# A change to a kernel

A Trainium2 kernel in raw Bass. Each change is traced through the code before it is run; then its result is given, and at the end why.

## The inputs

From the reference program:

~~~python
D_MODEL = 1024
BATCH = 1
SEQ = 256
DEPTH = 2
HEAD_DIM = 64
MLA_HEADS = 6
MLA_NOPE = 64
MLA_ROPE = 32
MLA_V = 64
MLA_Q_RANK = 256
MLA_KV_RANK = 128
ROPE_THETA = 10000.0
MLA_Q_BLOCK = 128
MOBA_HEADS = 6
MOBA_BLOCK = 256
MOBA_TOPK = 3
MOBA_Q_CHUNK = 32
DIL_PATTERNS = ((128, 1), (512, 4), (2048, 16))
DIL_GROUP_HEADS = 4
DIL_HEADS = DIL_GROUP_HEADS * len(DIL_PATTERNS)
N_ALIBI = DIL_HEADS + MOBA_HEADS
N_BRANCHES = 3
D_FF = 2816
NORM_EPS = 1e-6
NEG_INF = -1e30
MLA_IN = MLA_Q_RANK + MLA_KV_RANK + MLA_ROPE
MOBA_IN = 3 * MOBA_HEADS * HEAD_DIM
DIL_IN = 3 * DIL_HEADS * HEAD_DIM
GATE_IN = N_BRANCHES * D_MODEL
IN_COLS = MLA_IN + MOBA_IN + DIL_IN + GATE_IN
MLA_OUT = MLA_HEADS * MLA_V
MOBA_OUT = MOBA_HEADS * HEAD_DIM
DIL_OUT = DIL_GROUP_HEADS * HEAD_DIM
CHUNK = 64
Q_BLOCK = 128
LN_EPS = 1e-5
DEEPNORM_ALPHA = (2 * DEPTH) ** 0.25
DEEPNORM_BETA = (8 * DEPTH) ** -0.25
FFN_RES = 0.5
H_A = 8
HD_A = 64
ROT_A = HD_A // 4
ROPE_THETA_2 = 500000.0
H_B = 16
def setup_inputs(seed=0):
    out = dict(first_inputs(seed))
    for name, value in second_inputs(seed + 1).items():
        if name != "x":
            out[name + "_2"] = value
    return out
def setup_inputs(seed=0):
    import zlib
    import numpy as np
    out = dict(_drawn_inputs(seed))
    spreads = {}
    factors = {'ffn1_norm': 8.0,
     'mix_norm': 8.0,
     'q_norm': 8.0,
     'kv_norm': 8.0,
     'ffn2_norm': 8.0,
     'final_norm': 19.848,
     'gate_bias_2': 8.0,
     'diff_lambda_2': 6.29,
     'diff_subln_g_2': 33.563,
     'ssm_conv_b_2': 8.0,
     'ssm_A_log_2': 28.864,
     'ssm_D_2': 29.92,
     'ssm_norm_g_2': 26.24}
    for name, (base, spread) in spreads.items():
        noise = np.random.default_rng([zlib.crc32(name.encode()), seed]).standard_normal(out[name].shape)
        drawn = base * np.exp(spread * noise) if base else spread * noise
        out[name] = jnp.asarray(drawn.astype(out[name].dtype))
    for name, factor in factors.items():
        out[name] = (out[name] * factor).astype(out[name].dtype)
    return out
~~~

## The kernel

This version passes the check below. Parts that the changes do not touch are left out, as marked.

~~~python
import math
from collections import deque
from contextlib import ExitStack
import numpy as np
import concourse.bass as bass
from concourse import mybir
F32 = mybir.dt.float32
F32R = mybir.dt.float32r
ACT = mybir.ActivationFunctionType
ALU = mybir.AluOpType
AX_X = mybir.AxisListType.X
D = 1024
# ... lines 13 to 15 left out
PIECE = 1024
# ... lines 17 to 21 left out
QA, KA, VA, ZB, XBC, DTB, QC, KC, VC, GP = (0, 1024, 2048, 3072, 4096, 5632, 5648, 6672, 7696, 8720)
ALPHA = 4.0 ** 0.25
SLOPES = [2.0 ** (-8.0 * i / 18) for i in range(1, 19)]
def plan():
    pieces = []
    def gemm(key, idx, nk, ranges):
        width = sum(c1 - c0 for _, c0, c1 in ranges)
        per = PIECE // width
        for k in range(0, nk, per):
            pieces.append((key, width, [(idx, kt, ranges) for kt in range(k, min(nk, k + per))]))
# ... lines 32 to 66 left out
        for key, at in (("z", ZB), ("qa", QA), ("ka", KA), ("va", VA), ("qc", QC), ("kc", KC), ("vc", VC)):
# ... lines 68 to 83 left out
    out, at = [], 0
# ... lines 85 to 97 left out
    for i, (key, width, kts) in enumerate(plan()):
# ... lines 99 to 141 left out
class Signals:
# ... lines 143 to 148 left out
    def mark(self, kind, *key, by=1):
        self.n[kind] += by
        assert not self.sure or self.value[(kind, key)] == self.n[kind]
        self.value[(kind, key)] = self.n[kind]
        return self.sems[kind], by
    def at(self, kind, *key):
        return self.sems[kind], self.value[(kind, key)] if self.sure else 0
    def last(self, kind):
        return self.sems[kind], self.n[kind]
class Lane:
    def __init__(self, e):
        self.e, self.seen = e, {}
    def wait_ge(self, sem, v):
        if self.seen.get(sem.name, 0) < v:
            self.seen[sem.name] = v
            self.e.wait_ge(sem, v)
# ... lines 165 to 170 left out
class Ring:
    def __init__(self, bufs):
        self.free = deque((b, ()) for b in bufs)
    def get(self):
        return self.free.popleft()
    def put(self, buf, *events):
        self.free.append((buf, events))
class Halves:
    def __init__(self, name, hi, lo, nk, both=None):
        self.name, self.H, self.L, self.both, self.gen = name, hi, lo, both, 0
        self.ready = [[None, None] for _ in range(nk)]
        self.free = ()
# ... lines 183 to 186 left out
class Job:
    def __init__(self, xt, nk, outs, free):
        self.xt, self.H, self.L, self.nk, self.outs, self.free = xt, xt.H, xt.L, nk, outs, free
SLACK = 64
# ... lines 191 to 197 stand in the diff
    return 0, 0
PLACES = [place(key) for key, _, _ in plan()]
def upper(m, i):
    at = PLACES[i][0]
    return m["whi"][i % NHL][:, at:at + PIECE]
def lower(m, i):
    at = PLACES[i][1]
    return m["wlo"][i % NHL][:, at:at + PIECE]
def memory(nc, ctx):
    m = {}
    def sbuf(name, shape, dt=F32, scope=ctx):
        m[name] = scope.enter_context(nc.sbuf_tensor(name, shape, dt))
        return m[name]
    def lined(name, scope=ctx):
        rest = (at_line - nc.sbuf_base) % LINE // 32 * 32
        if rest:
            scope.enter_context(nc.sbuf_tensor(name + "_rest", [128, rest // 4], F32))
    def halves(name, nk, scope=ctx):
        lined(name, scope)
        m[name] = Halves(name, sbuf(name + "_hi", [128, nk, 256], F32R, scope),
                         sbuf(name + "_lo", [128, nk, 256], F32R, scope), nk)
    def many(name, n, shape, dt=F32, scope=ctx):
        m[name] = [sbuf(f"{name}{i}", shape, dt, scope) for i in range(n)]
    m["ps"] = [ctx.enter_context(nc.psum_tensor(f"ps{i}", [128, 512], F32)) for i in range(8)]
# ... lines 222 to 233 left out
    both = sbuf("xT_both", [128, 2, 8, 256], F32R)
# ... lines 235 to 240 left out
    with ExitStack() as b1:
        sbuf("rope1", [128, 2, 64], F32, b1)
        sbuf("causal", [128, 384], F32, b1)
        sbuf("dist", [128, 4, 384], F32, b1)
        ffn("1")
        with ExitStack() as ph:
            sbuf("qk1", [128, 18, 256], F32, ph)
            sbuf("v1", [128, 2, 1152], F32, ph)
# ... lines 249 to 251 left out
            many("sm1_", 2, [128, 384], F32, ph)
            many("pr1_", 9, [128, 384], F32, ph)
            many("pt1_", 3, [128, 384], F32, ph)
            with ExitStack() as pm:
                sbuf("lat", [128, 2, 416], F32, pm)
                sbuf("q_mla", [128, 2, 576], F32, pm)
                sbuf("k_mla", [128, 2, 576], F32, pm)
                sbuf("v_mla", [128, 2, 384], F32, pm)
                halves("cq", 2, pm)
                halves("ckv", 1, pm)
                sbuf("rope_a", [128, 2, 96], F32, pm)
                sbuf("rope_b", [128, 2, 96], F32, pm)
                many("qkT", 2, [96, 512], F32, pm)
            sbuf("g1", [128, 2, 3072], F32, ph)
# ... lines 266 to 272 stand in the diff
        sbuf("oa", [128, 2, 1024], F32, ph)
        sbuf("ob", [128, 2, 1024], F32, ph)
        many("sm2_", 2, [128, 385], F32, ph)
        many("pr2_", 4, [128, 384], F32, ph)
        many("pt2_", 4, [128, 384], F32, ph)
        sbuf("rw", [128, 256], F32, ph)
        sbuf("g2", [128, 6144], F32, ph)
        with ExitStack() as reg2:
            sbuf("bc", [128, 4, 256], F32, reg2)
            sbuf("xd", [128, 2, 1024], F32, reg2)
            many("sums", 2, [128, 4, 256], F32, reg2)
            many("decay", 2, [128, 4, 384], F32, reg2)
# ... lines 285 to 291 stand in the diff
        halves("oT2", 8, ph)
    return m
class Order:
    def __init__(self, m):
# ... lines 296 to 298 left out
        self.main, self.aux = Ring(m["ps"][0:4]), Ring(m["ps"][4:8])
# ... lines 300 to 312 left out
    def do(self, *step):
        self.steps.append(step)
# ... lines 315 to 320 left out
    def col(self, name, l, n, at=0):
# ... lines 322 to 355 left out
    def take(self, key, j=0):
# ... lines 357 to 391 left out
    def rows(self, i, t, job, banks=(0, 1), terms=(0, 1, 2), last=2):
        self.do("rows", i, t, job, self.lo_of[i], [job.xt.ready[kt][t] for _, kt, _ in self.pieces[i][2]], banks, terms,
                last)
    def gemm(self, key, xt, nk, outs, free, mid=None, pre=None, post=None, half=None):
# ... lines 396 to 399 left out
        for _ in range(total - late):
# ... lines 401 to 446 left out
    def gemm_w(self, key, xt, nk, outs, free, step="columns"):
        job = Job(xt, nk, outs, free)
        seen = 0
        while seen < nk:
            i = self.take(key)
            self.do(step, i, job, self.lo_of[i], [tuple(job.xt.ready[kt]) for _, kt, _ in self.pieces[i][2]])
            seen += len(self.pieces[i][2])
            tok = ("mm", i, 1)
            self.done()
        return tok
    def to_T(self, *args):
        for _ in self.to_T_steps(*args):
            pass
    def to_T_steps(self, src, after, nk, xt, gain=None):
# ... lines 461 to 470 left out
    def turn(self, src, after, t, ks, xt, gain=None):
# ... lines 472 to 485 left out
        def f(t, halves, banks=None):
# ... lines 487 to 498 left out
        def f(t, halves, _=None):
# ... lines 500 to 515 left out
        xt = self.m["xT"]
# ... lines 517 to 564 left out
        for _ in range(self.early):
# ... lines 566 to 570 left out
    def ffn(self, key, l, then, in_psum=False):
# ... lines 572 to 575 left out
        xt = m["xT"]
# ... lines 577 to 598 left out
        banks, free = self.two()
# ... lines 600 to 602 left out
        toks = self.gemm((key, "up", l, 0), xt, 8, [[(b, 0, 512)] for b in banks], free, mid,
# ... lines 604 to 621 left out
        xt.free = (tok,)
        (b01, n01), (b23, n23) = self.two(), self.two()
        for _ in (0, 1):
            self.aux.free.append(self.main.free.popleft())
        banks = [b01, b23]
# ... lines 627 to 637 left out
        toks = self.gemm((key, "down", l), hT, 22, [[(b, 512 * n, 512 * n + 512) for n, b in enumerate(bs)]
# ... lines 639 to 647 left out
    def product_out(self, key, l, then, half, in_psum=False):
# ... lines 649 to 651 left out
        for n in (0, 1):
# ... lines 653 to 666 left out
            toks = self.gemm((key, l, n), self.m["xT"], 8, [[(b, 0, 512)] for b in banks], free, mid if n else None,
# ... lines 668 to 677 left out
    def qk(self, heads, after):
        banks = [self.aux.get() for _ in heads]
        self.do("qk", heads, after, banks)
        return [b for b, _ in banks]
    def scores(self, key, ps, scale, bias, bias_there, nm, den, sms, slope=1.0):
# ... lines 683 to 685 left out
        def exps(prs):
            p, p_free = prs.get()
# ... lines 688 to 692 left out
        ps, free = self.aux.get()
# ... lines 694 to 699 left out
        ps, free = self.aux.get()
# ... lines 701 to 707 left out
        ps, free = self.aux.get()
# ... lines 709 to 711 left out
        key = (oT.name, oT.gen, k)
# ... lines 713 to 715 left out
    def mixer1(self, l, then):
        self.stage += 1
        m, xt = self.m, self.m["xT"]
        qk, v1 = m["qk1"], m["v1"]
# ... lines 720 to 811 left out
        banks, free = self.two()
        toks = self.gemm(("mla", l), xt, 8, [[(b[:, 0:416], 0, 416)] for b in banks], free, self.between)
# ... lines 814 to 826 left out
        for j in (0, 1):
            banks, free = self.two()
            toks = self.gemm(("uq", l, j), m["cq"], 2, [[(b[:, 0:288], 0, 288)] for b in banks], free)
# ... lines 830 to 833 left out
        for j in (0, 1):
            ring = self.aux if j else self.main
            (b0, f0), (b1, f1) = ring.get(), ring.get()
            toks = self.gemm(("ukv", l, j), m["ckv"], 1, [[(b[:, 0:384], 0, 384)] for b in (b0, b1)], [f0, f1])
# ... lines 838 to 840 left out
        def mla_heads():
            ring = Ring(m["qkT"])
            turned, probs, pT, normed = {}, {}, {}, {}
            for s in range(6 + 5):
# ... lines 845 to 848 left out
                if s < 6:
                    ps, free = self.aux.get()
                    b, b_free = ring.get()
# ... lines 852 to 872 left out
        def v_chunk(j):
            banks, free = self.two()
            toks = self.gemm(("v1", l, j), xt, 8, [[(b[:, 0:384], 0, 384)] for b in banks], free)
# ... lines 876 to 893 left out
        for c in range(6):
            banks, free = self.two()
            toks = self.gemm(("g1", l, c), xt, 8, [[(b, 0, 512)] for b in banks], free)
# ... lines 897 to 901 left out
        xt.free = (toks[1],)
# ... lines 903 to 905 left out
    def branches(self, key, l, order, ots, G, gate, dst, dst_free, second, third, plus):
        xt = self.m["xT"]
        self.fibers.append(second)
        for i, (r, nk) in enumerate(order):
            for n in (0, 1):
# ... lines 911 to 923 left out
                toks = self.gemm((key, l, r, n), ots[i], nk, [[(b, 0, 512)] for b in banks], free,
# ... lines 925 to 938 left out
    def mixer2(self, l, then):
        self.stage += 1
        m, xt = self.m, self.m["xT"]
# ... lines 942 to 945 left out
        qka = m["g2"][:, 0:4096].rearrange("p (a b) -> p a b", a=16)
# ... lines 947 to 949 left out
        def v_chunk(name, n, dst, mid=None, pre=None):
            banks, free = self.two()
            toks = self.gemm((name, l, n), xt, 8, [[(b, 0, 512)] for b in banks], free, mid, pre=pre)
# ... lines 953 to 960 left out
        (dtp,), free = self.one()
        i = self.take(("dt", l))
        self.do("dt_rows", i, Job(xt, 8, [dtp], free), self.lo_of[i], [tuple(r) for r in xt.ready])
        tok = ("mm", i, 1)
# ... lines 965 to 984 left out
        def conv_out(ct, acc):
# ... lines 986 to 1018 left out
        for _ in (0, 1):
            self.main.free.append(self.aux.free.popleft())
        for c in (2, 0, 1):
            banks, free = self.two()
            outs = [banks[i // 2][:, 256 * (i % 2):256 * (i % 2) + 256] for i in range(4)]
            tok = self.gemm_w(("xbc", l, c), xt, 8, outs, free)
            self.chain.append(conv_tiles(c, banks, outs, tok))
        for n in (0, 1):
            banks, free = self.two()
            outs = [banks[i // 2][:, 256 * (i % 2):256 * (i % 2) + 256] for i in range(4)]
# ... lines 1029 to 1061 left out
        def ssd_scale(g, r):
            ps, free = self.aux.get()
            self.do("ssd_scale", l, g, ps, free, r)
            self.aux.put(ps, ("vec", "ob", l, g))
        def last_norm():
            self.do("ssd_add", l, 1)
            yield
            yield
            r = ssd_mean(1)
            yield
            yield
            ssd_scale(1, r)
            yield
        self.chain.append(ssd())
        rot = Ring(m["rot"])
        def rope_chunk(name, n, base):
            banks, free = self.two()
# ... lines 1079 to 1102 stand in the diff
        for n in (0, 1):
            rope_chunk("ka", n, 8)
        v_chunk("va", 1, va)
        self.drain()
        self.spawn(last_norm())
        fence2 = (("vec", "ob", l, 0), ("vec", "ob", l, 1), ("att", "ssd", l, 3))
        def heads_a():
            probs, w, pT, banks, r_of, scaling = {}, {}, {}, {}, {}, []
            for s in range(16 + 5):
                if 0 <= s - 1 < 16:
                    probs[s - 1] = probs[s - 1](prs)
                if scaling:
                    h, ps, r = scaling.pop()
# ... lines 1116 to 1127 left out
                    w[h] = p0
                if s < 16:
                    h = s // 2
                    if s % 2 == 0:
# ... lines 1132 to 1138 stand in the diff
                    h = (s - 5) // 2
                    v = [va[:, t, 128 * h:128 * h + 128] for t in (0, 1)]
                    ps = self.values(("a", l, h), pT[h], v, 128, pts,
                                     (("copy_v", "va", l, h // 4, 0), ("copy_a", "va", l, h // 4, 1)))
                    r = self.stat(2)
                    jb, j_free = sms.get()
                    self.do("oa_out", l, h, ps, self.stat(2), self.stat(2), r, jb, j_free, r_of[h])
                    sms.put(jb, ("sumsq", "oa", l, h))
                    scaling.append((h, ps, r))
                yield
        self.fibers.append(heads_a())
        qkc, vc = m["qkc"], m["vc"]
        def qkc_chunk(name, n, base):
            banks, free = self.two()
            outs = [banks[i // 2][:, 256 * (i % 2):256 * (i % 2) + 256] for i in range(4)]
            tok = self.gemm_w((name, l, n), xt, 8, outs, free)
            for j in (0, 1):
                hh = base + 4 * n + 2 * j
                there = ("copy_a" if j else "copy_v", "qkc", l, hh)
                self.do("bank_out", there, qkc[:, hh:hh + 2, :].rearrange("p a b -> p (a b)"), banks[j][:, :],
# ... lines 1159 to 1209 left out
        oT.free = fence2
# ... lines 1211 to 1213 left out
        for c in range(6):
# ... lines 1215 to 1217 left out
            toks = self.gemm(("g2", l, c), xt, 8, [[(b, 0, 512)] for b in banks], free)
# ... lines 1219 to 1231 left out
        xt.free = (toks[1],)
        def sigmoid(r, t):
# ... lines 1234 to 1245 left out
        second = self.to_T_steps([oa[:, t, :] for t in (0, 1)], (("vec", "oa", l, 7), ("vec", "gs", l)), 8, xt,
                                 gsub.broadcast_to([128, 8]))
# ... lines 1248 to 1257 left out
    def build(self):
# ... lines 1259 to 1266 left out
        first, other = enter(0, [("x0",), ("x0b",)], True)
# ... lines 1268 to 1273 left out
        first, other = enter(1, [("x1",)] * 2, True)
# ... lines 1275 to 1305 left out
def bc1(ap, n):
    return ap.unsqueeze(1).broadcast_to([ap.shape[0], n, ap.shape[1]])
# ... lines 1308 to 1314 left out
def sync_program(engine, sg, m, steps, dram):
    sp, e, at, mark = Lane(engine), engine, sg.at, sg.mark
    blocks = place_pieces()
    offs = [0]
    for _, used in blocks:
        offs.append(offs[-1] + 128 * used)
    x, wpack, cols, rows, vrows, ident_d, bias_d, msk_d, rope_d, scratch, out = dram
    def begin(part):
        rows = x[0, 128 * part:128 * part + 128, :]
        if part == 0:
            for half, sem in zip((0, 512), ("x0", "x0b")):
                e.dma_start(m["x"][0][:, half:half + 512], rows[:, half:half + 512]).then_inc(*mark(sem, by=16))
        else:
            e.dma_start(m["x"][1][:, :], rows).then_inc(*mark("x1", by=16))
    def load(b, freed):
# ... lines 1330 to 1333 left out
        first = 0
        if b == 2:
            first = PIECE
            e.dma_start(dst[:, 0:first], src[:, 0:first]).then_inc(*mark("w2a", by=16))
        e.dma_start(dst[:, first:used], src[:, first:used]).then_inc(*mark(f"w{b % NRAW}", b, by=16))
    def tables1():
        e.dma_start(m["rope1"][:, :, :], rope_d[:, :, 0:64]).then_inc(*mark("rope1", by=16))
        e.dma_start(m["causal"][:, :], bias_d[4]).then_inc(*mark("causal", by=16))
        e.dma_start(m["dist"][:, :, :], bias_d[0:4].rearrange("n p c -> p n c")).then_inc(*mark("dist", by=16))
    def tables2(fence):
# ... lines 1344 to 1350 stand in the diff
        e.dma_start(m["vr"][i][:, :], vrows[row:row + 1, :].broadcast_to([128, D])).then_inc(*mark(f"vr{i}", n, by=16))
    def rows_in(l, fence):
        sp.wait_ge(*at(*fence[0]))
        e.dma_start(m["rw"][:, :], rows[l:l + 1, :].broadcast_to([128, 256])).then_inc(*mark("rw", l, by=16))
        e.dma_start(m["decay"][0][:, 3, :], msk_d).then_inc(*mark("tri", l, by=16))
    def sums(l, q):
        e.dma_start(m["sums"][q % 2][:, :, :],
                    scratch[l, 4 * q:4 * q + 4, :].unsqueeze(0).broadcast_to([128, 4, 256])
                    ).then_inc(*mark(f"ar{q % 2}", l, q, by=16))
    def dt_sums(l, _):
        sp.wait_ge(*at("vec", "arow", l))
        e.dma_start(scratch[l], m["decay"][0][0:16, 2, 0:256]).then_inc(*mark("scr", l, by=16))
# ... lines 1363 to 1369 left out
    def store(t, n):
        sp.wait_ge(*at("xn", 12, t, n))
        e.dma_start(out[0, 128 * t:128 * t + 128, 512 * n:512 * n + 512], halves_of(m["x"][t])[n]
                    ).then_inc(*mark("out", t, n, by=16))
# ... lines 1374 to 1378 left out
def tensor_program(engine, sg, m, steps, *_):
    pe, e, at, mark = Lane(engine), engine, sg.at, sg.mark
    pieces, ident = plan(), m["ident"]
    def rows(i, t, job, lo_there, ready, banks, terms, last):
        _, w, kts = pieces[i]
# ... lines 1384 to 1400 left out
        _, w, kts = pieces[i]
# ... lines 1402 to 1418 left out
        _, w, kts = pieces[i]
# ... lines 1420 to 1424 left out
        for _, kt, _ in kts:
# ... lines 1426 to 1431 left out
    def transpose(out, in_):
        k = in_.shape[0]
        return e.transpose(out, in_, ident[0:k, 0:k])
    def warm(n):
        pe.wait_ge(*at("zeros"))
        z = m["xn"]
        for _ in range(n):
            made = e.matmul(m["ps"][3][:, 0:384], z[:, 0, 0:128], z[:, 0, 0:384], start=True, stop=True)
        made.then_inc(*mark("att", "warm", n))
    def to_T(key, src, after, ps, free, xt, k, nk, *_):
# ... lines 1442 to 1447 left out
        made.then_inc(*mark("tr", *key))
    def turn(key, src, after, ps, free, xt, k, t, *_):
# ... lines 1450 to 1453 left out
        made.then_inc(*mark("tr", *key))
    def turn_h(s, c, h, ps, free, _):
# ... lines 1456 to 1462 left out
        made.then_inc(*mark("tr", "h", s, c))
    def scale_row(s, row, rstd, ps, free, _):
# ... lines 1465 to 1471 left out
    def mla_turn(l, h, ps, free, *_):
        for f in free:
            pe.wait_ge(*at(*f))
        for n, src in enumerate((m["q_mla"], m["k_mla"])):
            for t in (0, 1):
                if n == 0:
                    pe.wait_ge(*at("vec", "qrope", l, h // 3, t))
                else:
                    pe.wait_ge(*at("copy_a", "ukv", l, h // 3, t))
# ... lines 1481 to 1496 stand in the diff
        pe.wait_ge(*at("act", "conv_silu", l, ct))
        for t in (0, 1):
            made = transpose(ps[:, 128 * t:128 * t + 128], acc[:, 128 * t:128 * t + 128])
        made.then_inc(*mark("tr", "conv", l, ct))
    def dt_turn(l, ps, free):
# ... lines 1502 to 1507 left out
        made.then_inc(*mark("tr", "dt", l))
    def qk(heads, after, banks):
        for f in after:
            pe.wait_ge(*at(*f))
        for _, free in banks:
            for f in free:
                pe.wait_ge(*at(*f))
        for (_, qT, kT), (ps, _) in zip(heads, banks):
            e.matmul(ps[:, 0:128], qT[:, 0:128], kT[:, 0:128], start=True, stop=True)
        for (key, qT, kT), (ps, _) in zip(heads, banks):
            e.matmul(ps[:, 128:384], qT[:, 128:256], kT[:, 0:256], start=True, stop=True
                     ).then_inc(*mark("att", "s", *key))
    def turn_probs(key, p, after, ps, free, *_):
# ... lines 1521 to 1525 left out
        made.then_inc(*mark("tr", "p", *key))
# ... lines 1527 to 1533 left out
    def values_T(key, heads, qs, v, ps, free, after, first=True, last=True):
        for f in (*free, *after):
            pe.wait_ge(*at(*f))
        for head in heads:
            pe.wait_ge(*at("pT", *head))
# ... lines 1539 to 1543 left out
    def cb(l, g, ps, free):
        for f in free:
            pe.wait_ge(*at(*f))
        for i in range(4):
            pe.wait_ge(*at("copy_a", "bc", l, i))
# ... lines 1549 to 1577 left out
    def ssd_scale(l, g, ps, free, r):
        for f in free:
            pe.wait_ge(*at(*f))
        pe.wait_ge(*at("rstd", "ob", l, g))
        for t in (0, 1):
            made = e.matmul(ps[:, 128 * t:128 * t + 128], r[:, t:t + 1].broadcast_to([128, 128]), m["ident"][:, :],
                            start=True, stop=True)
# ... lines 1585 to 1591 stand in the diff
    return m["decay"][1][0:16, 0:2, :].rearrange("p a b -> p (a b)").rearrange("p (n x) -> p n x", n=6)
def scalar_program(engine, sg, m, steps, dram):
    act, e, at, mark = Lane(engine), engine, sg.at, sg.mark
    def begin(part):
        if part == 0:
            ident_d, cols = dram[5], dram[2]
            e.dma_start(m["ident"][:, :], ident_d).then_inc(*mark("id", by=16))
            e.dma_start(m["cols"][:, :], cols).then_inc(*mark("col", by=16))
    def hi(i, b, out, raw):
# ... lines 1601 to 1603 left out
        e.activation(out, raw, ACT.Copy).then_inc(*mark("hi", i))
    def to_T(key, src, after, ps, free, xt, k, nk, gain, xfree):
        act.wait_ge(*at("tr", *key))
        for f in xfree:
            act.wait_ge(*at(*f))
        if gain is None:
            made = e.activation(xt.H[:, k:k + nk, :].rearrange("p a b -> p (a b)"), ps[:, 0:256 * nk], ACT.Copy)
# ... lines 1611 to 1615 left out
    def turn(key, src, after, ps, free, xt, k, t, gain, xfree):
        act.wait_ge(*at("tr", *key))
# ... lines 1618 to 1627 left out
    def turn_h(s, c, h, ps, free, hT):
        act.wait_ge(*at("tr", "h", s, c))
        e.activation(hT.H[:, 2 * c:2 * c + 2, :].rearrange("p a b -> p (a b)"), ps[:, :], ACT.Copy
                     ).then_inc(*mark("xhi", "h", s, c))
    def halve_o(key, src, there, xt, k, n, xfree):
# ... lines 1633 to 1635 left out
        e.activation(xt.H[:, k:k + n, :], src, ACT.Copy).then_inc(*mark("xhi", *key))
    def scale_row(s, row, rstd, ps, free, row_free):
# ... lines 1638 to 1640 left out
        e.activation(row[:, :], ps[:, 0:256], ACT.Copy).then_inc(*mark("copy_a", "row", s))
# ... lines 1642 to 1650 left out
    def halve_h(s, c, h, hT):
        act.wait_ge(*at("gated", s, c, 0))
        e.activation(hT.H[:, c + 1, :], h[:, 0, :], ACT.Copy).then_inc(*mark("xhi", "h", s, c))
# ... lines 1654 to 1678 left out
    def turn_probs(key, p, after, ps, free, q, q_free):
        act.wait_ge(*at("tr", "p", *key))
        for f in q_free:
            act.wait_ge(*at(*f))
        e.activation(q[:, :], ps[:, 0:384], ACT.Copy).then_inc(*mark("pT", *key))
    def latents(l, banks, toks, ss, ms, r, fence):
        lat = m["lat"]
        act.wait_ge(*at(*fence[0]))
        for t in (0, 1):
            act.wait_ge(*at(*toks[t]))
# ... lines 1689 to 1691 left out
    def bank_out(there, out, bank, after):
        if there[0] == "copy_a":
            for f in after:
                act.wait_ge(*at(*f))
            e.activation(out, bank, ACT.Copy).then_inc(*mark(*there))
    def uq_out(l, j, t, bank, tok):
        act.wait_ge(*at(*tok))
        e.activation(m["q_mla"][:, t, 288 * j:288 * j + 288], bank[:, 0:288], ACT.Copy
                     ).then_inc(*mark("copy_a", "uq", l, j, t))
    def ukv_out(l, j, t, bank, tok):
        act.wait_ge(*at(*tok))
        p3 = bank[:, 0:384].rearrange("p (h d) -> p h d", h=3)
        k3 = m["k_mla"][:, t, 288 * j:288 * j + 288].rearrange("p (h d) -> p h d", h=3)
        e.activation(k3[:, :, 0:64], p3[:, :, 0:64], ACT.Copy).then_inc(*mark("copy_a", "ukv", l, j, t))
    def mla_turn(l, h, ps, free, b, b_free):
        act.wait_ge(*at("tr", "mlaT", l, h))
        for f in b_free:
            act.wait_ge(*at(*f))
        e.activation(b[:, :], ps[0:96, :], ACT.Copy).then_inc(*mark("copy_a", "mlaT", l, h))
# ... lines 1711 to 1749 left out
    def bc_out(l, i, acc):
        act.wait_ge(*at("vec", "conv", l, 8 + i))
        e.activation(m["bc"][:, i, :], acc[:, :], ACT.Silu).then_inc(*mark("copy_a", "bc", l, i))
# ... lines 1753 to 1755 left out
    def conv_out(l, ct, acc, ps, free):
        act.wait_ge(*at("tr", "conv", l, ct))
        e.activation(m["xd"][:, :, 128 * ct:128 * ct + 128], ps[:, 0:256].rearrange("p (t c) -> p t c", t=2), ACT.Copy
                     ).then_inc(*mark("copy_a", "conv", l, ct))
        d = COLS[("ssm_D_2", l)] + ct
        e.activation(tiles8(m["ob"])[:, ct, :], acc[:, :], ACT.Copy, scale=m["cols"][:, d:d + 1]
# ... lines 1762 to 1770 left out
    def halve_b(key, l, k, oT, free, gain):
        act.wait_ge(*at("vec", "ob", l, k // 4))
        for f in free:
            act.wait_ge(*at(*f))
# ... lines 1775 to 1789 stand in the diff
        for f in free:
            act.wait_ge(*at(*f))
        for t in (0, 1):
            made = e.activation(jb[:, 128 * t:128 * t + 128], ps[:, 128 * t:128 * t + 128], ACT.Square,
                                scale=r0[:, t:t + 1], accum_out=ss[:, t:t + 1])
        made.then_inc(*mark("sumsq", "oa", l, h))
    def stick_scores(l, h, ps, z, z_free, w, w_free):
# ... lines 1797 to 1802 left out
    def sigmoid(l, r, t, g):
# ... lines 1804 to 1806 left out
    run(engine, steps, {
        "begin": begin, "hi": hi, "to_T": to_T, "turn": turn, "turn_h": turn_h, "mean_square": mean_square, "silu": silu, "gate_in": gate_in,
        "scale_row": scale_row, "halve_h": halve_h, "halve_o": halve_o,
        "exps": exps, "turn_probs": turn_probs, "latents": latents, "bank_out": bank_out, "uq_out": uq_out,
# ... lines 1811 to 1817 stand in the diff
    def step(made):
        made.then_inc(*mark("vec", "step", sg.n["vec"]))
        dve.wait_ge(*last("vec"))
    def begin(part):
        if part == 0:
            e.memset(m["xn"][:, 0, 0:384], 0.0).then_inc(*mark("zeros"))
    def lo(i, out, raw, hi, _):
        dve.wait_ge(*at("hi", i))
        e.tensor_tensor(out, raw, hi.bitcast(F32), sub).then_inc(*mark("lo", i))
    def to_T(key, src, after, ps, free, xt, k, nk, gain, xfree):
        dve.wait_ge(*at("xhi", *key))
        if gain is None:
            hi = xt.H[:, k:k + nk, :].rearrange("p a b -> p (a b)")
            made = e.tensor_tensor(xt.L[:, k:k + nk, :].rearrange("p a b -> p (a b)"), ps[:, 0:256 * nk],
                                   hi.bitcast(F32), sub)
        else:
            for j in range(nk):
                made = e.scalar_tensor_tensor(out=xt.L[:, k + j, :], in0=ps[:, 256 * j:256 * j + 256],
                                              scalar=gain[:, k + j:k + j + 1], in1=xt.H[:, k + j, :].bitcast(F32),
                                              op0=mul, op1=sub)
# ... lines 1838 to 1855 left out
    def mean_square(en, t, halves, rows, xn_free, ss, ms, r):
        dve.wait_ge(*at("sumsq", en, t))
        step(e.tensor_scalar(ms, ss[:, 0:1], ss[:, 1:2], 1.0 / D, add, mul))
        e.tensor_scalar(ms, ms, 1e-6, None, add).then_inc(*mark("msq", en, t))
# ... lines 1860 to 1870 left out
    def layernorm(en, t, banks, st, mv, ve, r, lg, tg, lb, tb):
# ... lines 1872 to 1874 left out
        e.tensor_scalar(ve, mv[:, 1:2], 1e-5, None, add).then_inc(*mark("msq", en, t))
        dve.wait_ge(*at(*tg))
        dve.wait_ge(*at(*tb))
        for n in (0, 1):
            e.scalar_tensor_tensor(out=banks[n][:, :], in0=banks[n][:, :], scalar=mv[:, 0:1], in1=halves_of(lg)[n],
                                   op0=sub, op1=mul).then_inc(*mark("vec", "centred", en, t, n))
            dve.wait_ge(*at("rstd", en, t))
            dve.wait_ge(*at("vec", "centred", en, t, n))
            e.scalar_tensor_tensor(out=halves_of(m["x"][t])[n], in0=banks[n][:, :], scalar=r, in1=halves_of(lb)[n],
                                   op0=mul, op1=add).then_inc(*mark("xn", en, t, n))
# ... lines 1885 to 1892 left out
    def gate_in(s, c, h, h_free, bank, tok, row):
        if row is not None:
# ... lines 1895 to 1897 left out
            dve.wait_ge(*at("copy_a", "row", s))
# ... lines 1899 to 1907 left out
    def halve_o(key, src, there, xt, k, n, xfree):
        dve.wait_ge(*at("xhi", *key))
        e.tensor_tensor(xt.L[:, k:k + n, :], src, xt.H[:, k:k + n, :].bitcast(F32), sub).then_inc(*mark("xlo", *key))
# ... lines 1911 to 1929 left out
        made = e.tensor_reduce(nm[:, 1:2], sm[:, 128:384], AX_X, amax, negate=True)
# ... lines 1931 to 1938 left out
        e.tensor_scalar(p[:, 128:384], p[:, 128:384], r[:, 1:2], None, mul).then_inc(*mark("vec", "norm", *key))
# ... lines 1940 to 1958 left out
        e.tensor_scalar(p[:, 128:384], p[:, 128:384], r[:, 1:2], None, mul).then_inc(*mark("vec", "norm", "di", l, h))
    def rope(dst, src, t, h, products, sums):
        cc, ss = m["rope1"][:, t, 0:32], m["rope1"][:, t, 32:64]
        a3 = m["rope_a"][:, t, 0:32 * h].rearrange("p (h d) -> p h d", h=h)
        b3 = m["rope_b"][:, t, 0:32 * h].rearrange("p (h d) -> p h d", h=h)
        dve.wait_ge(*at("rope1"))
        e.tensor_tensor(a3, src, bc1(cc, h), mul)
        e.tensor_tensor(b3, src, bc1(ss, h), mul).then_inc(*mark(*products))
        dve.wait_ge(*at(*products))
        e.tensor_tensor(dst[:, :, 0:16], a3[:, :, 0:16], b3[:, :, 16:32], sub)
        e.tensor_tensor(dst[:, :, 16:32], a3[:, :, 16:32], b3[:, :, 0:16], add).then_inc(*mark(*sums))
    def latents(l, banks, toks, ss, ms, r, fence):
        lat = m["lat"]
        for t in (0, 1):
# ... lines 1973 to 1979 left out
            e.tensor_copy(m["k_mla"][:, t, :].rearrange("p (h d) -> p h d", h=6)[:, :, 64:96],
                          bc1(lat[:, t, 384:416], 6)).then_inc(*mark("vec", "krope", l, t))
# ... lines 1982 to 1991 left out
    def uq_out(l, j, t, bank, tok):
        dst = m["q_mla"][:, t, 288 * j:288 * j + 288].rearrange("p (h d) -> p h d", h=3)[:, :, 64:96]
        src = bank[:, 0:288].rearrange("p (h d) -> p h d", h=3)[:, :, 64:96]
        dve.wait_ge(*at("copy_a", "uq", l, j, t))
        rope(dst, src, t, 3, ("copy_v", "uq", l, j, t), ("vec", "qrope", l, j, t))
    def ukv_out(l, j, t, bank, tok):
        dve.wait_ge(*at("copy_a", "ukv", l, j, t))
        p3 = bank[:, 0:384].rearrange("p (h d) -> p h d", h=3)
        v3 = m["v_mla"][:, t, 192 * j:192 * j + 192].rearrange("p (h d) -> p h d", h=3)
        e.tensor_copy(v3, p3[:, :, 64:128]).then_inc(*mark("copy_v", "ukv", l, j, t))
    def merge(key, l, i, n, t, a, g, bank, tok, gate, plus, free):
# ... lines 2003 to 2012 left out
        if i == 2:
            dve.wait_ge(*at("merge", key, l, i, n, t))
            dve.wait_ge(*at("merge_p", key, l, n, t))
            e.tensor_tensor(a, a, g, add).then_inc(*mark("vec", "merged", key, l, n, t))
    def scalars(l, nlam, gsub, aneg, sd, es, fence):
        d3 = m["sm2_"][0][:, 0:128].rearrange("p (a b) -> p a b", a=2)
# ... lines 2019 to 2022 left out
        e.tensor_reduce(sd, d3, AX_X, add).then_inc(*mark("vec", "lam_dot", l))
        lam_init = 0.8 - 0.6 * math.exp(-0.3 * l)
        dve.wait_ge(*at("act", "lam_e", l))
        e.tensor_scalar(nlam, es[:, 1:2], es[:, 0:1], -lam_init, sub, add).then_inc(*mark("vec", "nlam", l))
# ... lines 2027 to 2029 left out
        e.tensor_scalar(aneg[0:16, :], aneg[0:16, :], -1.0, None, mul).then_inc(*mark("vec", "an", l))
# ... lines 2031 to 2035 left out
    def dt_sums(l, aneg):
# ... lines 2037 to 2050 left out
        e.tensor_scalar(crow[:, 0, :], arow[:, 0:128], -1.0, None, mul).then_inc(*mark("vec", "crow0", l))
        e.tensor_scalar(crow[:, 4, :], arow[:, 128:256], -1.0, None, mul).then_inc(*mark("vec", "crow4", l))
# ... lines 2053 to 2059 left out
        e.tensor_scalar(crow[:, 3, :], crow[:, 2, :], tot[2], None, add).then_inc(*mark("vec", "crow", l))
    def dt_turn(l, ps, free):
        dve.wait_ge(*at("tr", "dt", l))
# ... lines 2063 to 2096 left out
    def ssd_out(l, q, ps):
        dve.wait_ge(*at("att", "ssd", l, q))
        for n in (0, 1):
# ... lines 2100 to 2102 left out
            e.tensor_tensor(o, o, ps[:, 256 * n:256 * n + 256], add).then_inc(*mark("vec", "ssd_sum", l, q, n))
# ... lines 2104 to 2106 left out
    def ssd_add(l, g):
# ... lines 2108 to 2110 left out
        step(e.tensor_tensor(pair8(m["xn"], 2 * g), pair8(m["xn"], 2 * g), pair8(m["xn"], 2 * g + 1), add))
        e.tensor_tensor(z[:, 4 * g, :], z[:, 4 * g, :], z[:, 4 * g + 1, :], add).then_inc(*mark("vec", "ssd_ss", l, g))
    def ssd_mean(l, g, ps, free, ve, r):
        dve.wait_ge(*at("att", "ob", l, g))
        e.tensor_scalar(ve, ps[:, 0:2], 1e-5, None, add).then_inc(*mark("msq", "ob", l, g))
    def ssd_scale(l, g, ps, free, r):
        dve.wait_ge(*at("att", "rob", l, g))
        o = tiles8(m["ob"])[:, 4 * g:4 * g + 4, :]
        e.tensor_tensor(o, o, bc1(ps[:, 0:256], 4), mul).then_inc(*mark("vec", "ob", l, g))
    def halve_b(key, l, k, oT, free, gain):
        dve.wait_ge(*at("xhi", *key))
        for j in (k, k + 1):
# ... lines 2123 to 2143 stand in the diff
        step(e.reciprocal(r[:, 2:4], d1))
        dve.wait_ge(*at("vec", "nlam", l))
        step(e.scalar_tensor_tensor(out=r[:, 2:4], in0=r[:, 2:4], scalar=nlam, in1=d0, op0=mul, op1=mul))
        sl = [slice(0, 128), slice(128, 384)]
        for t in (0, 1):
            made = e.scalar_tensor_tensor(out=p0[:, sl[t]], in0=p1[:, sl[t]], scalar=r[:, 2 + t:3 + t],
                                          in1=p0[:, sl[t]], op0=mul, op1=add)
        made.then_inc(*mark("vec", "diff", l, h))
    def oa_out(l, h, ps, ss, ms, r, jb, free, r0):
        dve.wait_ge(*at("sumsq", "oa", l, h))
        e.tensor_scalar(ms, ss, 1.0 / 128, 1e-5, mul, add).then_inc(*mark("msq", "oa", l, h))
# ... lines 2155 to 2159 left out
    def stick_scores(l, h, ps, z, z_free, w, w_free):
# ... lines 2161 to 2176 left out
        e.tensor_tensor(z[:, :], z[:, :], w[:, 1:385], mul).then_inc(*mark("vec", "stick", l, h))
    def gate2(l, c, t, g, bank, row, tok, there, fence):
# ... lines 2179 to 2181 left out
        e.tensor_tensor(g, bank[:, :], row, add).then_inc(*mark("merge", "gate2", l, c, t))
# ... lines 2183 to 2198 left out
def gpsimd_program(engine, sg, m, steps, *_):
    pool, e, at, mark = Lane(engine), engine, sg.at, sg.mark
# ... lines 2201 to 2217 left out
    def oa_out(l, h, ps, ss, ms, r, *_):
# ... lines 2219 to 2224 left out
    def merge(key, l, i, n, t, a, g, *_):
        if i == 1:
            pool.wait_ge(*at("merge", key, l, 0, n, t))
            pool.wait_ge(*at("merge", key, l, 1, n, t))
            e.tensor_tensor(a, a, g, ALU.add).then_inc(*mark("merge_p", key, l, n, t))
    def conv_out(l, ct, acc, ps, free):
        pool.wait_ge(*at("copy_a", "conv", l, ct))
# ... lines 2232 to 2236 left out
    def decay_cb(l, q):
# ... lines 2238 to 2240 left out
        e.tensor_tensor(w, w, bc1(m["cb"][:, q // 2, :], 4), ALU.mult).then_inc(*mark("pool", "decay_cb", l, q))
# ... lines 2242 to 2259 left out
def constants():
    f = np.float32
    q = np.arange(128)[:, None]
    k = np.arange(128)[None, :]
    def three(fn):
        return np.concatenate([fn(q, k), fn(q + 128, k), fn(q + 128, k + 128)], axis=1)
    bias = np.zeros((7, 128, 384), f)
    allowed = [lambda a, b: (a >= b) & (a - b <= 128), lambda a, b: (a >= b) & ((a - b) % 4 == 0),
               lambda a, b: (a >= b) & ((a - b) % 16 == 0), lambda a, b: a >= b]
    for i, ok in enumerate(allowed):
        bias[i] = three(lambda a, b: np.where(ok(a, b), (b - a).astype(f), f(NEG)).astype(f))
    bias[4] = three(lambda a, b: np.where(a >= b, f(0), f(NEG)))
    bias[5] = three(lambda a, b: np.where(a > b, f(0), f(NEG)))
    bias[6] = three(lambda a, b: np.where(b // 64 <= a // 64, f(0), f(NEG)))
    msk = np.zeros((128, 384), f)
    msk[:, 0:128] = (k >= q)
    msk[:, 128:256] = 1.0
    msk[:, 256:384] = (k >= q)
    pos = np.arange(256, dtype=f)
    inv1 = f(10000.0) ** (-np.arange(0, 32, 2, dtype=f) / f(32))
    a1 = (pos[:, None] * inv1[None, :]).astype(f)
# ... lines 2281 to 2295 stand in the diff
    wpack = _np.empty(total, _np.float32)
    at = 0
    for ps, used in blocks:
        dst = wpack[at:at + 128 * used].reshape(128, used)
        at += 128 * used
        for i, off, n in ps:
            _, width, kts = pieces[i]
            for idx, kt, ranges in kts:
                for name, c0, c1 in ranges:
                    dst[:, off:off + c1 - c0] = a[name][idx][128 * kt:128 * kt + 128, c0:c1]
                    off += c1 - c0
    cols = _np.zeros((128, NCOLS), _np.float32)
    for name, l, c, n in _COLS:
        v = a[name][l]
        if name == "ssm_conv_w_2":
            cols[:, c:c + n] = v.reshape(4, 12, 128).transpose(2, 1, 0).reshape(128, 48)
        elif name == "ssm_D_2":
            cols[:, c:c + n] = _np.repeat(v, 64).reshape(n, 128).T
        elif v.size == 16:
            cols[:16, c] = v
        else:
            cols[:, c:c + n] = v.reshape(n, 128).T
    rows = a["diff_lambda_2"].reshape(2, 256)
    vr = [a["final_norm"]]
    for l in (0, 1):
        vr += [a["ln1_g_2"][l], a["ln1_b_2"][l], a["gate_bias_2"][l, 0], a["gate_bias_2"][l, 1],
               a["gate_bias_2"][l, 2], a["ln2_g_2"][l], a["ln2_b_2"][l], a["ln3_g_2"][l], a["ln3_b_2"][l]]
# ... lines 2323 to 2329 stand in the diff
    out = nc.dram_tensor("out_0", (1, 256, 1024), _mybir.dt.float32, kind="ExternalOutput").ap()
    bass_two_blocks(nc, *args, scratch, out)
    r = _run(nc, [arrays], core_ids=[0])
    return r.results[0]["out_0"]
~~~

## The check

Each version is built for the chip and then run in the instruction-level simulator with its race detector on. The run must end, and the outputs must be finite and agree with the reference within bounds. A version can fail by a data race, a semaphore race, a deadlock, NaN or inf, wrong values, a read of memory that it has not written, or a refusal by the build. The simulator fills memory that was never written with NaN and refuses most reads of bytes that still belong to an earlier tile.

## Change 1, to the kernel above

~~~diff
--- before.py
+++ after.py
@@ -191,7 +191,7 @@
 COLUMNS_AT = 16, 16
 WIDE_AT = 16, 16
 def place(key):
-    if key[0] in ("qk1", "z", "xbc", "qc", "kc"):
+    if key[0] in ("qk1", "z", "xbc", "qa", "ka", "qc", "kc"):
         return COLUMNS_AT
     if key[1] == "up" and key[3] > 0:
         return WIDE_AT
@@ -266,7 +266,7 @@
     many("vr", 2, [128, D])
     sbuf("strict", [128, 384])
     sbuf("chunk", [128, 384])
-    sbuf("rope2", [128, 2, 32])
+    sbuf("rope2", [128, 2, 256])
     sbuf("ends", [128, 384])
     ffn("2")
     with ExitStack() as ph:
@@ -285,7 +285,6 @@
             sbuf("cb", [128, 2, 384], F32, reg2)
             many("conv", 4, [128, 256], F32, reg2)
             many("rot", 2, [128, 512], F32, reg2)
-            many("rot_t", 2, [128, 128], F32, reg2)
             sbuf("dt8", [128, 8, 16], F32, reg2)
         sbuf("qkc", [128, 16, 256], F32, ph)
         sbuf("vc", [128, 2, 1024], F32, ph)
@@ -1079,24 +1078,16 @@
             if (name, n) == ("ka", 0):
                 for _ in (0, 1):
                     self.aux.free.append(self.main.free.popleft())
-            toks = self.gemm((name, l, n), xt, 8, [[(b, 0, 512)] for b in banks], free)
+            outs = [banks[i // 2][:, 256 * (i % 2):256 * (i % 2) + 256] for i in range(4)]
+            tok = self.gemm_w((name, l, n), xt, 8, outs, free)
             def post():
-                bufs = []
-                for t in (0, 1):
+                for j in (0, 1):
                     buf, b_free = rot.get()
-                    self.do("rope2", name, l, n, t, banks[t], toks[t], buf, b_free)
-                    self.main.put(banks[t], ("vec", "rope2", name, l, n, t))
-                    bufs.append(buf)
-                yield
-                yield
-                for k in (0, 2):
-                    ps, p_free = self.aux.get()
-                    self.do("rope2_turn", name, l, n, k, base + 4 * n + k, bufs, ps, p_free, qka)
-                    self.aux.put(ps, ("copy_a", "qka", l, base + 4 * n + k))
-                    if k == 0:
-                        yield
-                for t in (0, 1):
-                    rot.put(bufs[t], ("tr", "rope2", name, l, n, 2))
+                    hh = base + 4 * n + 2 * j
+                    self.do("rope2", l, hh, banks[j], tok, buf, b_free, qka[:, hh:hh + 2, :])
+                    self.main.put(banks[j], ("vec", "cosine", l, hh))
+                    rot.put(buf, ("vec", "rot", l, hh))
+                    yield
             self.spawn(post())
         for n in (0, 1):
             rope_chunk("qa", n, 0)
@@ -1132,7 +1123,7 @@
                         banks[s], banks[s + 1] = self.qk(
                             [(("a2", l, s + j), qka[64 * j:64 * j + 64, h, :], qka[64 * j:64 * j + 64, 8 + h, :])
                              for j in (0, 1)],
-                            (("copy_a", "qka", l, h - h % 2), ("copy_a", "qka", l, 8 + h - h % 2)))
+                            (("vec", "rot", l, h - h % 2), ("vec", "rot", l, 8 + h - h % 2)))
                     probs[s] = self.scores(("a2", l, s), banks[s], 0.125, m["chunk"][:, :], ("chunk",),
                                            self.stat(2), self.stat(2), sms)
                 if s >= 5 and s % 2 == 1 and (s - 5) // 2 < 8:
@@ -1344,7 +1335,7 @@
         sp.wait_ge(*at(*fence[0]))
         e.dma_start(m["strict"][:, :], bias_d[5]).then_inc(*mark("strict", by=16))
         e.dma_start(m["chunk"][:, :], bias_d[6]).then_inc(*mark("chunk", by=16))
-        e.dma_start(m["rope2"][:, :, :], rope_d[:, :, 64:96]).then_inc(*mark("rope2", by=16))
+        e.dma_start(m["rope2"][:, :, :], rope_d[:, :, 64:320]).then_inc(*mark("rope2", by=16))
     def vrow(i, n, row, freed):
         for f in freed:
             sp.wait_ge(*at(*f))
@@ -1481,16 +1472,6 @@
                     pe.wait_ge(*at("vec", "krope", l, t))
                 made = transpose(ps[0:96, 256 * n + 128 * t:256 * n + 128 * t + 128], src[:, t, 96 * h:96 * h + 96])
         made.then_inc(*mark("tr", "mlaT", l, h))
-    def rope2_turn(name, l, n, k, at_, bufs, ps, free, _):
-        for f in free:
-            pe.wait_ge(*at(*f))
-        for t in (0, 1):
-            pe.wait_ge(*at("vec", "rot", name, l, n, t))
-        for j in (0, 1):
-            for t in (0, 1):
-                made = transpose(ps[:, 256 * j + 128 * t:256 * j + 128 * t + 128],
-                                 bufs[t][:, 128 * (k + j):128 * (k + j) + 128])
-        made.then_inc(*mark("tr", "rope2", name, l, n, k))
     def conv_out(l, ct, acc, ps, free):
         for f in free:
             pe.wait_ge(*at(*f))
@@ -1585,7 +1566,7 @@
         made.then_inc(*mark("att", "rob", l, g))
     run(engine, steps, {
         "warm": warm, "rows": rows, "columns": columns, "dt_rows": dt_rows, "to_T": to_T, "turn": turn, "turn_h": turn_h,
-        "scale_row": scale_row, "mla_turn": mla_turn, "rope2_turn": rope2_turn, "conv_out": conv_out, "dt_turn": dt_turn, "qk": qk,
+        "scale_row": scale_row, "mla_turn": mla_turn, "conv_out": conv_out, "dt_turn": dt_turn, "qk": qk,
         "turn_probs": turn_probs, "values": values, "values_T": values_T, "cb": cb, "ssd": ssd,
         "ssd_mean": ssd_mean, "ssd_scale": ssd_scale})
 def crow_of(m):
@@ -1775,15 +1756,13 @@
         for j in (k, k + 1):
             made = e.activation(oT.H[:, j, :], tiles8(m["ob"])[:, j, :], ACT.Copy, scale=gain[:, j:j + 1])
         made.then_inc(*mark("xhi", *key))
-    def rope2(name, l, n, t, bank, tok, buf, free):
+    def rope2(l, hh, bank, tok, buf, free, _):
         act.wait_ge(*at(*tok))
         for f in free:
             act.wait_ge(*at(*f))
-        e.activation(buf[:, :], bank[:, :], ACT.Copy).then_inc(*mark("copy_a", "rope2", name, l, n, t))
-    def rope2_turn(name, l, n, k, hh, bufs, ps, free, qka):
-        act.wait_ge(*at("tr", "rope2", name, l, n, k))
-        e.activation(qka[:, hh:hh + 2, :].rearrange("p a b -> p (a b)"), ps[:, :], ACT.Copy
-                     ).then_inc(*mark("copy_a", "qka", l, hh))
+        for g in range(4):
+            made = e.activation(buf[32 * g:32 * g + 32, :], bank[32 * (g ^ 1):32 * (g ^ 1) + 32, :], ACT.Copy)
+        made.then_inc(*mark("copy_a", "swapped", l, hh))
     def oa_out(l, h, ps, ss, ms, r, jb, free, r0):
         act.wait_ge(*at("vec", "diff", l, h))
         act.wait_ge(*at("att", "v", "a", l, h))
@@ -1811,7 +1790,7 @@
         "ukv_out": ukv_out, "mla_turn": mla_turn, "dil_weights": dil_weights, "gate1": gate1, "z_out": z_out,
         "scalars": scalars, "dt_soft": dt_soft, "conv_first": conv_first, "bc_out": bc_out, "conv_silu": conv_silu,
         "conv_out": conv_out, "decay_exp": decay_exp, "ssd_square": ssd_square, "halve_b": halve_b, "rope2": rope2,
-        "rope2_turn": rope2_turn, "oa_out": oa_out, "stick_scores": stick_scores, "sigmoid": sigmoid})
+        "oa_out": oa_out, "stick_scores": stick_scores, "sigmoid": sigmoid})
 def vector_program(engine, sg, m, steps, *_):
     dve, e, at, mark, last = Lane(engine), engine, sg.at, sg.mark, sg.last
     sub, add, mul, amax, amin = ALU.subtract, ALU.add, ALU.mult, ALU.max, ALU.min
@@ -2123,21 +2102,15 @@
             made = e.scalar_tensor_tensor(out=oT.L[:, j, :], in0=tiles8(m["ob"])[:, j, :], scalar=gain[:, j:j + 1],
                                           in1=oT.H[:, j, :].bitcast(F32), op0=mul, op1=sub)
         made.then_inc(*mark("xlo", *key))
-    rotated = []
-    def rope2(name, l, n, t, bank, tok, buf, free):
-        p3 = bank[:, :].rearrange("p (h d) -> p h d", h=8)[:, :, 0:16]
-        d3 = buf[:, :].rearrange("p (h d) -> p h d", h=8)
-        a3, b3 = (r[:, :].rearrange("p (h d) -> p h d", h=8) for r in m["rot_t"])
-        dve.wait_ge(*at("copy_a", "rope2", name, l, n, t))
+    def rope2(l, hh, bank, tok, buf, free, out):
+        dve.wait_ge(*at("copy_a", "swapped", l, hh))
         dve.wait_ge(*at("rope2"))
-        if rotated:
-            dve.wait_ge(*at(*rotated.pop()))
-        e.tensor_tensor(a3, p3, bc1(m["rope2"][:, t, 0:16], 8), mul)
-        e.tensor_tensor(b3, p3, bc1(m["rope2"][:, t, 16:32], 8), mul).then_inc(*mark("vec", "rope2", name, l, n, t))
-        dve.wait_ge(*at("vec", "rope2", name, l, n, t))
-        e.tensor_tensor(d3[:, :, 0:8], a3[:, :, 0:8], b3[:, :, 8:16], sub)
-        e.tensor_tensor(d3[:, :, 8:16], a3[:, :, 8:16], b3[:, :, 0:8], add).then_inc(*mark("vec", "rot", name, l, n, t))
-        rotated.append(("vec", "rot", name, l, n, t))
+        e.tensor_tensor(out, bank[:, :].rearrange("p (a b) -> p a b", a=2), bc1(m["rope2"][:, 0, :], 2), mul
+                        ).then_inc(*mark("vec", "cosine", l, hh))
+        b3 = buf[:, :].rearrange("p (a b) -> p a b", a=2)
+        e.tensor_tensor(b3, b3, bc1(m["rope2"][:, 1, :], 2), mul).then_inc(*mark("vec", "sine", l, hh))
+        dve.wait_ge(*at("vec", "sine", l, hh))
+        e.tensor_tensor(out, out, b3, add).then_inc(*mark("vec", "rot", l, hh))
     def diff(l, h, p0, p1, d0, d1, r, nlam):
         dve.wait_ge(*at("exp", "a2", l, 2 * h + 1))
         e.reciprocal(r[:, 0:2], d0)
@@ -2281,15 +2254,29 @@
     inv2 = f(500000.0) ** (-np.arange(8, dtype=f) * f(2.0) / f(16))
     a2 = (pos[:, None] * inv2[None, :]).astype(f)
     c1, s1, c2, s2 = np.cos(a1), np.sin(a1), np.cos(a2), np.sin(a2)
-    rope = np.concatenate([c1, c1, s1, s1, c2, c2, s2, s2], axis=1).astype(f)
-    rope = np.ascontiguousarray(rope.reshape(2, 128, 96).transpose(1, 0, 2))
+    rope = np.zeros((128, 2, 320), f)
+    rope[:, :, 0:64] = np.concatenate([c1, c1, s1, s1], axis=1).reshape(2, 128, 64).transpose(1, 0, 2)
+    rope[:, 0, 64:] = 1.0
+    for first in (0, 64):
+        rope[first:first + 8, 0, 64:] = rope[first + 32:first + 40, 0, 64:] = c2.T
+        rope[first:first + 8, 1, 64:] = -s2.T
+        rope[first + 32:first + 40, 1, 64:] = s2.T
     return np.eye(128, dtype=f), bias, msk, rope
+def rotary_order():
+    order = np.arange(GP + 3072)
+    head = np.r_[0:8, 16:40, 8:16, 40:64]
+    for first in range(QA, QA + 1024, 64):
+        order[first:first + 64] = first + head
+    for first in range(KA, KA + 1024, 64):
+        order[first:first + 64] = first + head
+    return order
 def kernel(**inputs):
     import numpy as _np
     import concourse.bacc as _bacc
     from concourse import mybir as _mybir
     from concourse.bass_utils import run_bass_kernel_spmd as _run
     a = {k: _np.ascontiguousarray(v) for k, v in inputs.items()}
+    a["w_mix_in_2"] = _np.ascontiguousarray(a["w_mix_in_2"][:, :, rotary_order()])
     blocks = place_pieces()
     pieces = plan()
     total = sum(128 * used for _, used in blocks)
@@ -2323,7 +2310,7 @@
     ident, bias, msk, rope = constants()
     arrays = {"in_x": a["x"], "in_w": wpack, "in_cols": cols, "in_rows": _np.ascontiguousarray(rows),
               "in_vrows": _np.stack(vr), "in_ident": ident, "in_bias": bias, "in_msk": msk, "in_rope": rope}
-    nc = _bacc.Bacc("TRN2", target_bir_lowering=False, num_devices=1, dynamic_dma_scratch_size=8192)
+    nc = _bacc.Bacc("TRN2", target_bir_lowering=False, num_devices=1, dynamic_dma_scratch_size=4096)
     args = [nc.dram_tensor(k, v.shape, _mybir.dt.from_np(v.dtype), kind="ExternalInput").ap()
             for k, v in arrays.items()]
     scratch = nc.dram_tensor("scratch", (2, 16, 256), _mybir.dt.float32, kind="Internal").ap()
~~~

### Trace

1. Hunks in order.
- `place` gives "qa" and "ka" `COLUMNS_AT` (16, 16).
- `rope2` goes from [128,2,32] to [128,2,256].
- `rot_t` goes.
- `rope_chunk` uses `gemm_w`, one `rope2` step per bank, no `rope2_turn`, no aux bank.
- The `qk` wait moves from `("copy_a","qka",..)` to `("vec","rot",l,..)`.
- The rope2 DMA reads columns 64:320.
- PE's `rope2_turn` and its table entry go.
- ACT's `rope2` becomes four 32-partition copies; ACT's `rope2_turn` goes.
- DVE's `rope2` is rewritten.
- `constants` builds a (128,2,320) table; `rotary_order` permutes weight columns.
- DMA scratch shrinks from 8192 to 4096.

2. Product shape. `outs = [banks[i // 2][:, 256 * (i % 2):...]]` gives i=0: bank 0 columns 0:256, i=1: bank 0 columns 256:512, i=2 and 3: bank 1. This is the form that `xbc`, the `for n in (0, 1)` block after it and `qkc_chunk` hand to `gemm_w`. Width 512 gives per = 1024 // 512 = 2, so pieces cover kt 0-1, 2-3, 4-5, 6-7; four takes, `seen` 2, 4, 6, 8. The token is `("mm", i, 1)` of the last piece. Could two groups in one 2 KiB bank clear each other's bits? The body of `columns` is left out, but it gets the same out list here as from "qc". The key is in the `place` list like the other column users, so the operands sit at the same offset. No new flag pattern arises.

3. Which rows hold what? Tile i of chunk n holds columns 128*(4n+i) onward, two 64-wide heads. For base 0, n=0, j=0: hh=0, j=1: hh=2; n=1: 4, 6. For base 8: 8, 10, 12, 14. `qka[:, hh:hh + 2, :]` is [128,2,256], and `bank.rearrange("p (a b) -> p a b", a=2)` has that shape. `qk` reads `qka[64*j:64*j+64, h, :]`: head j of tile h, as before.

4. Is the rotation right? `head = np.r_[0:8, 16:40, 8:16, 40:64]` has 8+24+8+24 = 64 entries. Position 0-7 holds dims 0-7, position 32-39 holds dims 8-15. The swap `buf[32g:] <- bank[32(g^1):]` is g=0 from 32, g=1 from 0, g=2 from 96, g=3 from 64. Row 0 then has x1 in `bank` and x2 in `buf`: x1*c + x2*(-s). Row 32: x2*c + x1*s. The old code formed x1*c - x2*s and x2*c + x1*s. Row 70 lies in first=64, 64..71, and pairs with 102. Other rows have cosine 1.0 and sine 0 from `np.zeros`. q and k carry the same permutation, so their dot products are unchanged. Values agree.

5. Table shapes. `c2.T` is (8,256), the slice `[first:first+8, 0, 64:]` is (8,256). `c1,c1,s1,s1` is 64 wide, and `rope1` still loads 0:64 with cosine at 0:32 and sine at 32:64. `rope_d[:, :, 64:320]` matches [128,2,256]. The order array has GP+3072 = 11792 entries; six gate chunks of 512 from GP are 3072, so no gate column is cut. Packing reads `a[name]` after the permutation is assigned.

6. Operand rules. The ACT copies read PSUM and write SBUF, fp32, 32 partitions starting at 0, 32, 64 or 96; dim 0 steps one row on either side. DVE's cosine has one PSUM and one SBUF input, so the limit of one PSUM tensor in the Trainium skill's PSUM page holds. Sine and the final add read two SBUF tensors, all starting at partition 0, so the different-quadrant hazard does not apply.

7. Does the single increment on the last of four copies cover the rest? `made.then_inc(*mark("copy_a", "swapped", l, hh))` sits on g=3. The Trainium skill's TensorE page calls ScalarE a strict FIFO, so g=0..2 finish before it. DVE waits for it before reading `bank`, hence no ACT/DVE bank collision. PE gets the bank back on `("vec","cosine",l,hh)`, and cosine itself follows "swapped", so both readers are through.

8. DVE order. Cosine marks vec value n, sine n+1. The add reads `out` (cosine) and `b3` (sine) and is preceded by the wait on sine's n+1, which on one counter also covers n. The in-place sine is elementwise over the same pattern. The add marks "rot", and `rot.put(buf, ("vec","rot",l,hh))` makes ACT's next write wait for it. Two buffers: hh=0 takes 0, hh=2 takes 1, hh=4 takes 0 after rot(0), and so on to hh=14 on buffer 1. All earlier steps stand earlier in each engine's list, so no cycle.

9. Does the PE see finished data? For h=0, waits rot 0 and rot 8; h=7 waits rot 6 and rot 14. Every key is marked. Former transpose waits vanish with the transposes. Whether left-out lines name a removed key cannot be seen.

10. qka's writer moves from ACT to DVE. In layer 1, g2's old contents were gates read by DVE and by gpsimd's `merge` at i==1. DVE waits `merge_p` before the final add at i==2, so DVE already knows those reads are over. After heads, gate writes to g2 follow PE reads through lines left out and untouched.

11. Does the bank ring run dry? main holds 6 after the borrow. A post now returns one bank per resume rather than both at the first. Two resumes suffice, and each `gemm_w` calls `self.done()` four times. How `done` resumes spawned work is left out; `self.drain()` follows "va" 1. Nothing printed shows an empty ring.

12. Overlay after reg2. Offsets: bc 0, xd 4096, sums 12288, decay 20480, cb 32768, conv 35840, rot 39936, then dt8 at 44032 instead of 45056. qkc ends at 16384, vc at 24576, oT2 at 40960 plus padding, touching rot. `oT.free = fence2` includes `("vec","ob",l,1)`; `last_norm` is spawned after the drain, so that mark comes after every rot. The last user of rot is now DVE on the same counter, which closes it.

13. Space. rope2 adds 2048-256 = 1792 bytes; rot_t returns 1024 inside reg2; the scratch cut returns 4096. Net is a gain even outside reg2, save for `lined` padding whose LINE is left out. The scratch serves software descriptors, and all printed DMAs leave from sync or scalar. rope2 and what follows shift over block 1's bytes; the `tables2` fence stands first, its event is left out.

14. Weighing. No printed line breaks. The riskiest new access is DVE's in-place add on `out` with ACT's swapped buffer, closed by `dve.wait_ge(*at("vec", "sine", l, hh))` and the "swapped" wait. Remaining doubt lies in padding, fences after the shift and bank return. The forecast is that the version passes.

Verdict before the run: it passes the check (chance of passing: 83 in 100).

### Result

The version passed the check. It also gave the right result on a Trainium2 chip.

## Why change 1 passed

A near version failed with a data race:

~~~text
PsumBankConflict: PSUM bank conflict (core 0): DVE READ(ps7) and the earlier Activation READ(ps7) both use PSUM bank 7, partitions 0-31, and nothing orders them: the earlier instruction is Activation instruction #1199 and engine DVE is only synchronized with Activation instructions through #1195.
Prior Instruction I-4997 : ACT Activation out=[dt.float32@rot0_set+16384:[[512, 32], [1, 512]]] in=[dt.float32@ps7_set:[[512, 32], [1, 512]], 0, 1, 0] func=ActivationFunctionType.Copy 
[cut]
~~~

From that version to this one:

~~~diff
--- before.py
+++ after.py
@@ -1086,5 +1086,5 @@
                     hh = base + 4 * n + 2 * j
                     self.do("rope2", l, hh, banks[j], tok, buf, b_free, qka[:, hh:hh + 2, :])
-                    self.main.put(banks[j], ("copy_a", "swapped", l, hh), ("vec", "cosine", l, hh))
+                    self.main.put(banks[j], ("vec", "cosine", l, hh))
                     rot.put(buf, ("vec", "rot", l, hh))
                     yield
@@ -2104,10 +2104,9 @@
         made.then_inc(*mark("xlo", *key))
     def rope2(l, hh, bank, tok, buf, free, out):
-        dve.wait_ge(*at(*tok))
+        dve.wait_ge(*at("copy_a", "swapped", l, hh))
         dve.wait_ge(*at("rope2"))
         e.tensor_tensor(out, bank[:, :].rearrange("p (a b) -> p a b", a=2), bc1(m["rope2"][:, 0, :], 2), mul
                         ).then_inc(*mark("vec", "cosine", l, hh))
         b3 = buf[:, :].rearrange("p (a b) -> p a b", a=2)
-        dve.wait_ge(*at("copy_a", "swapped", l, hh))
         e.tensor_tensor(b3, b3, bc1(m["rope2"][:, 1, :], 2), mul).then_inc(*mark("vec", "sine", l, hh))
         dve.wait_ge(*at("vec", "sine", l, hh))
~~~

The easiest break is inside `rope2`. Two engines read one PSUM bank, as they did in the old `rope2`: ACT's four copies for the swap, and DVE's cosine product, which takes `bank[:, :]` directly. Both need only the product to be finished, so data flow alone does not order them. `dve.wait_ge(*at("copy_a", "swapped", l, hh))` before the cosine product does. The mark sits on the last of the four ACT copies, and ScalarE's queue is strict FIFO by the Trainium skill's TensorE page.

The near version waited there for `tok` and placed the "swapped" wait only before the sine product. Its message names two reads of ps7, partitions 0-31. ACT #1199 reads 32 partitions and writes at `rot0_set+16384`, which is 32 rows of 512 elements: the g=1 copy. The DVE read is cut off; likely it is the cosine product. DVE was synchronized only through #1195.

The rule is in the message and in the Trainium skill's PSUM page: two engines on one bank and quadrant collide, reads against reads included.

Moving the wait also makes `("vec", "cosine", l, hh)` sufficient for returning the bank, because cosine now follows the swap. Permuted weights, the table rows and `qka`'s layout agree, so the values hold.

The trace in hindsight. The forecast was right. Step 7 decided it: it asked whether ACT and DVE could meet on the bank and closed that with the "swapped" wait, also noting that cosine's mark covers both readers at bank return. The near run confirms this was the live risk. Step 2 rested on the left-out body of `columns`, step 9 on possible users of removed keys, step 10 on the later gate writes, step 11 on `done`, and step 13 on `LINE` and the fence event. The pass settles these for the checked build: the space fits, no key is missing, no bank wait stalls, and no race was reported over `g2` or the overlay. The chip run gave the right result.

To carry over. When a change lets a second engine read a PSUM bank directly beside ScalarE, check that the two engines' reads of one bank and quadrant are ordered one after the other, even when both only read, and that the event or events returning the bank cover both.
